# Transformer stack of feed-forward, differential and grouped attention, and mixer layers

A Trainium2 kernel in Tile, and a series of changes to it. Each change is traced through the code, then its result is given.

Each layer is a phase whose last product, `contract`, leaves sums in PSUM tiles tagged `ps`; a residual step then adds them to the token rows `h`. Each `mm3` product is three float32r matmuls on `hi` and `lo` parts, which ScalarE and VectorE split off into tiles of the `ws` or arena pools. While `contract` runs its last rows, the next phase's `enter` queues normalisation (`stats`), transposes into `xT` (`turn`) and its own first products (`lead`). Each queued step carries a modelled due time, and `issue` calls the steps in the order of those times. That order is the order in which the code is traced, so it alone decides whether a read of `xT` comes after its write; Tile derives semaphores and slots from it.

## The inputs

The reference program's inputs, by name, type and shape:

~~~text
x: float32 [1, 256, 1024]
c: float32 [1, 1024]
ctx: float32 [1, 256, 1024]
c_ctx: float32 [1024]
ada_w: float32 [2, 1024, 9216]
ada_b: float32 [2, 9216]
norm_g: float32 [2, 6, 1024]
ffn_w_in: float32 [2, 2, 1024, 5632]
ffn_w_out: float32 [2, 2, 2816, 1024]
da_w_in: float32 [1, 1024, 3072]
da_lambda: float32 [1, 4, 64]
da_subln: float32 [1, 128]
da_w_out: float32 [1, 1024, 1024]
ga_w_in: float32 [1, 1024, 1536]
ga_q_norm: float32 [1, 128]
ga_k_norm: float32 [1, 128]
ga_w_out: float32 [1, 1024, 1024]
mla_w_in: float32 [0, 1024, 416]
mla_q_norm: float32 [0, 256]
mla_kv_norm: float32 [0, 128]
mla_w_uq: float32 [0, 256, 1536]
mla_w_ukv: float32 [0, 128, 2048]
mla_w_out: float32 [0, 1024, 1024]
swa_w_in: float32 [0, 1024, 1280]
swa_sink: float32 [0, 16]
swa_w_out: float32 [0, 1024, 1024]
norm_ffn1_2: float32 [1, 1024]
ffn1_gate_2: float32 [1, 1024, 2816]
ffn1_up_2: float32 [1, 1024, 2816]
ffn1_down_2: float32 [1, 2816, 1024]
norm_mix_2: float32 [1, 1024]
w_in_2: float32 [1, 1024, 5888]
w_up_a_2: float32 [1, 256, 1024]
w_up_b_2: float32 [1, 512, 1024]
w_out_2: float32 [1, 1024, 1024]
norm_ffn2_2: float32 [1, 1024]
ffn2_gate_2: float32 [1, 1024, 2816]
ffn2_up_2: float32 [1, 1024, 2816]
ffn2_down_2: float32 [1, 2816, 1024]
norm_final_2: float32 [1024]
~~~

## The kernel

This version passes the check below. Parts that the changes do not touch are left out, as marked.

~~~python
from contextlib import ExitStack
import concourse.bass as bass
import concourse.tile as tile
from concourse import mybir
from concourse._compat import with_exitstack
F32 = mybir.dt.float32
F32R = mybir.dt.float32r
AF = mybir.ActivationFunctionType
ALU = mybir.AluOpType
AX = mybir.AxisListType
P = 128
D = 1024
KB = D // P
S = 256
DFF = 2816
NJ = DFF // P
EPS = 1e-6
GA_SCALE = 128.0 ** -0.5
N_RAW = 5
N_WS = 8
N_SCR = 6
N_ARENA = 34
class Split:
    def __init__(self, pool, tag, name, nblk, width):
        self.width = width
        self.kpu = 1024 // width
        n = -(-nblk // self.kpu)
        self.hi = [pool.tile([P, self.kpu, width], F32R, tag=tag, name=f"{name}_h{i}") for i in range(n)]
        self.lo = [pool.tile([P, self.kpu, width], F32R, tag=tag, name=f"{name}_l{i}") for i in range(n)]
    def at(self, which, k, c0=0, c1=None):
        u = (self.hi if which == 0 else self.lo)[k // self.kpu]
        return u[:, k % self.kpu, c0:(self.width if c1 is None else c1)]
# ... lines 33 to 35 left out
    def __init__(self):
        self.todo = []
    def add(self, due, fn):
        self.todo.append((due, len(self.todo), fn))
    def steps(self, due, steps):
        for dt, fn in steps:
            self.add(due + dt, fn)
    def issue(self):
        for _, _, fn in sorted(self.todo, key=lambda x: x[:2]):
            fn()
class Kern:
    def __init__(self, ctx, tc, a):
# ... lines 48 to 50 left out
        ep = lambda **kw: ctx.enter_context(tc.tile_pool(**kw))
# ... lines 52 to 60 left out
    def nm(self, s):
        self.n += 1
        return f"{s}{self.n}"
    def ps(self):
        return self.psp.tile([P, 512], F32, tag="ps", name=self.nm("ps"))
    def unit(self, shape, dt=F32):
        return self.ar.tile(shape, dt, tag="u", name=self.nm("u"))
    def scr(self, shape):
        return self.scrp.tile(shape, F32, tag="scr", name=self.nm("scr"))
    def small(self, n):
        return self.sm.tile([P, n], F32, tag=f"sm{n}", name=self.nm("sm"))
    def asplit(self, nblk, width):
        return Split(self.ar, "u", self.nm("s"), nblk, width)
    def split(self, hi, lo, src):
        self.nc.scalar.activation(hi, src, AF.Copy)
        self.nc.vector.tensor_tensor(lo, src, hi.bitcast(F32), ALU.subtract)
    def split_scaled(self, hi, lo, src, scale):
        self.nc.scalar.activation(hi, src, AF.Copy, scale=scale)
        self.nc.vector.scalar_tensor_tensor(lo, src, scale, hi.bitcast(F32), ALU.mult, ALU.subtract)
    def mm3(self, out, lhi, llo, rhi, rlo, start, stop):
        mm = self.nc.tensor.matmul
        mm(out, lhi, rhi, start=start, stop=False)
        mm(out, lhi, rlo, start=False, stop=False)
        mm(out, llo, rhi, start=False, stop=stop)
    def wdma(self, src, shape):
        raw = self.rawp.tile(shape, F32, tag="raw", name=self.nm("raw"))
        self.nc.sync.dma_start(raw, src)
        return raw
    def wsplit(self, raw, arena=False):
        shape = raw.shape
        if arena:
            hi, lo = self.unit(shape, F32R), self.unit(shape, F32R)
        else:
            hi = self.wsp.tile(shape, F32R, tag="ws", name=self.nm("wh"))
            lo = self.wsp.tile(shape, F32R, tag="ws", name=self.nm("wl"))
        self.split(hi, lo, raw)
        return hi, lo
    def wload(self, src, shape, arena=False):
        return self.wsplit(self.wdma(src, shape), arena)
    def wdma256(self, w, c0):
        return [
            self.wdma(w[512 * x:512 * x + 512, c0:c0 + 256].rearrange("(k p) c -> p k c", p=P), [P, 4, 256])
            for x in range(2)
        ]
    def wcols(self, w, c0, nk=KB):
        return self.wload(w[:, c0:c0 + P].rearrange("(k p) c -> p k c", p=P), [P, nk, P])
    def wrows(self, w, k, arena=False):
        return self.wload(w[k * P:(k + 1) * P, :], [P, D], arena)
    def wpair(self, w, kp, c0, n=512):
        return self.wload(
            w[kp * 256:(kp + 1) * 256, c0:c0 + n].rearrange("(k p) c -> p k c", p=P), [P, 2, n]
        )
    def setup(self):
        nc, a, cp = self.nc, self.a, self.cp
        self.ident = cp.tile([P, P], F32, name="ident")
        nc.sync.dma_start(self.ident, a["k_ident"])
        self.junk = cp.tile([P, 512], mybir.dt.bfloat16, name="junk")
        self.mhalf = cp.tile([P, 1], F32, name="mhalf")
        nc.vector.memset(self.mhalf, -0.5)
        cc = cp.tile([16, P], F32, name="cc")
        nc.sync.dma_start(cc[0:8, :], a["c"].rearrange("b (k p) -> (b k) p", p=P))
        nc.sync.dma_start(cc[8:16, :], a["c_ctx"].rearrange("(k p) -> k p", p=P))
        pt = self.ps()
        nc.tensor.transpose(pt[:, 0:16], cc, self.ident[0:16, 0:16])
        self.sc = cp.tile([P, KB, 32], F32, name="sc")
        nc.vector.memset(self.sc, 0.0)
        nc.scalar.activation(
            self.sc[:, :, 0:2], pt[:, 0:16].rearrange("p (s k) -> p k s", s=2), AF.Silu
        )
        self.adab = [self.cols(a["ada_b"][0].rearrange("(k p) -> k p", p=P), 72, "adab0")]
        self.ng = self.cols(a["norm_g"].rearrange("l n (k p) -> (l n k) p", p=P), 96, "ng")
        self.mods = [cp.tile([P, 72, 2], F32, name=f"mods{i}") for i in range(2)]
        self.amod = [cp.tile([P, 3, 2, KB], F32, name=f"amod{i}") for i in range(2)]
        self.gmod = [cp.tile([P, 3, 2, KB], F32, name=f"gmod{i}") for i in range(2)]
        self.sel = cp.tile([P, 2, 2], F32, name="sel")
        iv = self.ident.rearrange("p (h q r) -> p h q r", h=2, q=2)
        nc.vector.tensor_tensor(self.sel, iv[:, 0, :, 0:2], iv[:, 1, :, 0:2], ALU.add)
    def setup_late(self):
        nc, a, cp = self.nc, self.a, self.cp
        self.adab.append(self.cols(a["ada_b"][1].rearrange("(k p) -> k p", p=P), 72, "adab1"))
        n2 = cp.tile([24, P], F32, name="n2")
        for i, nme in enumerate(("norm_ffn1_2", "norm_mix_2", "norm_ffn2_2")):
            nc.scalar.dma_start(n2[8 * i:8 * i + 8, :], a[nme].rearrange("b (k p) -> (b k) p", p=P))
        self.n2 = self.cols(None, 24, "n2c", rows=n2)
    def cols(self, src, n, name, rows=None):
        nc = self.nc
        if rows is None:
            rows = self.scr([n, P])
            nc.scalar.dma_start(rows, src)
        pt = self.ps()
        nc.tensor.transpose(pt[:, 0:n], rows, self.ident[0:n, 0:n])
        t = self.cp.tile([P, n], F32, name=name)
        nc.vector.tensor_copy(t, pt[:, 0:n])
        return t
    def ada_group(self, i, gi):
        nc = self.nc
        w = self.a["ada_w"][i]
        ng = 4 if gi < 4 else 2
        pm = self.ps()
        for k in range(KB):
            for h in range(ng // 2):
                raw = self.rawp.tile([P, D], F32, tag="raw", name=self.nm("ada"))
# ... lines 163 to 192 left out
    def fill(self, n=1):
        while n and self.pending:
            if next(self.pending[0], self) is self:
                self.pending.pop(0)
            else:
                n -= 1
    def mod_a(self, i, j):
        for s in range(2):
            m = 3 * j + 1
            self.nc.vector.scalar_tensor_tensor(
                self.amod[i][:, j, s, :], self.mods[i][:, m * 8:m * 8 + 8, s], 1.0,
                self.ng[:, (6 * i + 2 * j) * 8:(6 * i + 2 * j) * 8 + 8], ALU.add, ALU.mult,
            )
    def mod_g(self, i, j):
        for s in range(2):
            m = 3 * j + 2
            self.nc.vector.scalar_tensor_tensor(
                self.gmod[i][:, j, s, :], self.mods[i][:, m * 8:m * 8 + 8, s],
                1.0 if j == 1 else 0.5,
                self.ng[:, (6 * i + 2 * j + 1) * 8:(6 * i + 2 * j + 1) * 8 + 8], ALU.mult, ALU.mult,
            )
# ... lines 214 to 225 left out
    def half_squares(self, src, ss):
        self.nc.scalar.activation(self.junk, src, AF.Square, scale=1.0 / 32, accum_out=ss)
    def rstd(self, ss):
        nc = self.nc
        v, r = self.small(1), self.small(1)
        nc.vector.scalar_tensor_tensor(v, ss[:, 0:1], EPS, ss[:, 1:2], ALU.add, ALU.add)
        nc.gpsimd.tensor_tensor(r, v, self.mhalf, ALU.pow)
        return r
    def rstd_of(self, ss, n, width):
        nc = self.nc
        v = self.small(width)
        nc.vector.tensor_scalar(v, ss, 1.0 / n, EPS, ALU.mult, ALU.add)
        r = self.small(width)
        nc.gpsimd.tensor_tensor(r, v, self.mhalf[:, 0:1].to_broadcast([P, width]), ALU.pow)
        return r
    def gated(self, h, y, g, half):
        nc = self.nc
        st = Rec()
        st.yg = []
        def products(k):
            if k == 0:
                st.ss = self.small(2)
            t = self.scr([P, 512])
            nc.vector.tensor_tensor(t, y[k], g[:, k * 512:(k + 1) * 512], ALU.mult)
            self.half_squares(y[k], st.ss[:, k:k + 1])
            st.yg.append(t)
        def stat():
            st.r = self.rstd(st.ss)
        def add():
            for k in range(2):
                sl = slice(k * 512, (k + 1) * 512)
                nc.vector.scalar_tensor_tensor(h[:, sl], st.yg[k], st.r, h[:, sl], ALU.mult, ALU.add)
        return [(-half, lambda: products(0)), (0.0, lambda: products(1)), (0.8, stat), (1.6, add)], 2.4, 0.6
    def plain(self, h, y, half, w=0.5):
        def add(k):
            sl = slice(k * 512, (k + 1) * 512)
            self.nc.vector.scalar_tensor_tensor(h[:, sl], y[k], w, h[:, sl], ALU.mult, ALU.add)
        return [(-half, lambda: add(0)), (0.0, lambda: add(1))], 0.2, half
    def begin(self, lT, nk, nt, w, tail):
        c = Rec()
        c.lT, c.nk, c.nt, c.w, c.tail = lT, nk, nt, w, tail
        c.y = [None] * nt
        c.ws = {}
        c.done = set()
        return c
    def load_rows(self, c, ks, arena=False):
        for kk in ks:
            c.ws[kk] = self.wrows(c.w, kk, arena)
    def piece(self, c, t, ks, halves=(0, 1)):
        if c.y[t] is None:
            c.y[t] = [self.ps(), self.ps()]
        for hf in halves:
            sl = slice(hf * 512, (hf + 1) * 512)
            for k in ks:
                hi, lo = c.ws[k]
                self.mm3(c.y[t][hf], c.lT.at(0, k, t * P, (t + 1) * P), c.lT.at(1, k, t * P, (t + 1) * P),
                         hi[:, sl], lo[:, sl], k == 0, k == c.nk - 1)
                c.done.add((t, k))
    def contract(self, c, residual, nxt):
        nk, nt, tail = c.nk, c.nt, c.tail
        for k0 in range(0, nk - tail, 2):
            if k0 not in c.ws:
                self.load_rows(c, (k0, k0 + 1))
            for t in range(nt):
                if (t, k0) not in c.done:
                    self.piece(c, t, (k0, k0 + 1))
        ks = range(nk - tail, nk)
        self.load_rows(c, ks, arena=True)
        o = Order()
        step = 0.216 * 6 * tail
        for t in range(nt):
            for hf in range(2):
                o.add(step * (t + hf / 2), lambda t=t, hf=hf: self.piece(c, t, ks, (hf,)))
        done = []
        for t in range(nt):
            steps, took, half = residual(t, c.y[t], step / 2)
            o.steps(step * (t + 1) + 0.2, steps)
            done.append((step * (t + 1) + 0.2 + took, half))
        nxt.enter(o, done, step * nt)
        o.issue()
    def to_features(self, out_hi, out_lo, src, nb, scale=1.0):
        pt = self.ps().rearrange("p (b t) -> p b t", t=P)
        for b in range(nb):
            self.nc.tensor.transpose(pt[:, b, :], src[:, b * P:(b + 1) * P], self.ident)
        self.split_scaled(out_hi, out_lo, pt[:, 0:nb, :], scale)
    def transposed_probs(self, pT, p, t, nk):
        pt = self.ps().rearrange("p (b t) -> p b t", t=P)
        for b in range(nk):
            self.nc.tensor.transpose(pt[:, b, :], p[:, b * P:(b + 1) * P], self.ident)
        sl = slice(t * P, (t + 1) * P)
        self.split(pT[0][:, 0:nk, sl], pT[1][:, 0:nk, sl], pt[:, 0:nk, :])
    def pipeline(self, items, stages, lags):
        for step in range(len(items) + max(x for x in lags if x is not None)):
            for fn, lag in zip(stages, lags):
                if lag is None:
                    fn(step)
                elif 0 <= step - lag < len(items):
                    fn(items[step - lag])
class Phase:
    T = S
    def __init__(self, k):
        self.k = k
        self.nc = k.nc
        self.a = k.a
        self.nt = self.T // P
    def scale(self, s):
        raise NotImplementedError
    def bias(self, s):
        return None
    def stats(self, t, half=0.0):
        k, h = self.k, self.h[t]
        st = Rec()
        def squares(hf):
            if hf == 0:
                st.ss = k.small(2)
            k.half_squares(h[:, hf * 512:(hf + 1) * 512], st.ss[:, hf:hf + 1])
        def rstd():
            st.r = k.rstd(st.ss)
        def rows():
            self.xn[t] = k.unit([P, D])
            for hf in range(2):
                sl = slice(hf * 512, (hf + 1) * 512)
                self.nc.vector.tensor_scalar(self.xn[t][:, sl], h[:, sl], st.r, None, ALU.mult)
        return [(-half, lambda: squares(0)), (0.0, lambda: squares(1)), (0.8, rstd), (1.5, rows)], 2.2
    def turn(self, tiles, blocks):
        nc, k = self.nc, self.k
        w = P * len(tiles)
        s = tiles[0] // 2
        pt = k.ps()[:, 0:len(blocks) * w].rearrange("p (b t) -> p b t", t=w)
        for q, b in enumerate(blocks):
            for x, t in enumerate(tiles):
                nc.tensor.transpose(pt[:, q, x * P:(x + 1) * P], self.xn[t][:, b * P:(b + 1) * P], k.ident)
        A, B = self.scale(s), self.bias(s)
        c0 = tiles[0] * P
        for q, b in enumerate(blocks):
            hi, lo = self.xT.at(0, b, c0, c0 + w), self.xT.at(1, b, c0, c0 + w)
            if B is None:
                k.split_scaled(hi, lo, pt[:, q, :], A[:, b:b + 1])
            else:
                f = k.scr([P, w])
                nc.scalar.activation(f, pt[:, q, :], AF.Identity, scale=A[:, b:b + 1], bias=B[:, b:b + 1])
                nc.vector.tensor_copy(hi, f)
                nc.vector.tensor_tensor(lo, f, hi.bitcast(F32), ALU.subtract)
    def enter(self, o, done, t_end):
        self.xT = self.k.asplit(KB, self.T)
        self.xn = [None] * self.nt
        ready = []
        for t in range(self.nt):
            steps, took = self.stats(t, done[t][1])
            o.steps(done[t][0], steps)
            ready.append(done[t][0] + took)
        self.ready = ready
        if self.T == 512:
            for s in range(2):
                for kk in range(4):
                    o.add(ready[2 * s + 1] + 0.9 * kk,
                          lambda s=s, kk=kk: self.turn((2 * s, 2 * s + 1), (2 * kk, 2 * kk + 1)))
        else:
            for t in range(2):
                for kk in range(2):
                    o.add(ready[t] + 0.9 * kk, lambda t=t, kk=kk: self.turn((t,), range(4 * kk, 4 * kk + 4)))
        self.lead(o, t_end)
    def lead(self, o, t_end):
        pass
    def columns(self, p, w, t0, t1):
        hi, lo = w
        for b in range(KB):
            self.k.mm3(p[:, t0:t1], hi[:, b, :], lo[:, b, :],
                       self.xT.at(0, b, t0, t1), self.xT.at(1, b, t0, t1), b == 0, b == KB - 1)
    def tokens(self, pp, w, kp, tiles, n=512):
        hi, lo = w
        for t in tiles:
            for q in range(2):
                b = 2 * kp + q
                self.k.mm3(pp[t][:, 0:n], self.xT.at(0, b, t * P, (t + 1) * P), self.xT.at(1, b, t * P, (t + 1) * P),
                           hi[:, q, :], lo[:, q, :], b == 0, b == KB - 1)
class Modulated(Phase):
    def __init__(self, k, i, j):
        self.i, self.j = i, j
        super().__init__(k)
    def scale(self, s):
        return self.k.amod[self.i][:, self.j, s, :]
    def bias(self, s):
        m = 3 * self.j
        return self.k.mods[self.i][:, m * 8:m * 8 + 8, s]
    def gates(self):
        self.g = [self.k.bcast_rows(self.k.gmod[self.i][:, self.j, s, :]) for s in range(self.nout // 2)]
    def residual(self, t, y, half):
        return self.k.gated(self.h[t], y, self.g[t // 2], half)
class Ffn:
    def next_pair(self, q, jp):
        k = self.k
        w, c0 = (self.wg, self.wu)[q]
        self.w[q] = [k.wsplit(x) for x in k.wdma256(w, c0 + jp * 256)]
        self.p[q] = [k.ps(), k.ps()]
    def lead(self, o, t_end):
        if self.T == S:
            return self.lead_tokens(o, t_end)
        k = self.k
        self.begun = S
        self.w = [None, None]
        self.p = [[None, None] for _ in range(2)]
        def dma(q):
            if q == 0:
                self.raw = [None, None]
            w, c0 = (self.wg, self.wu)[q]
            self.raw[q] = k.wdma256(w, c0)
        def split(q):
            self.w[q] = [k.wsplit(x) for x in self.raw[q]]
            self.p[q] = [k.ps(), k.ps()]
        for q in range(2):
            o.add(t_end - 10 + q, lambda q=q: dma(q))
            o.add(t_end - 5 + 4 * q, lambda q=q: split(q))
            for c in range(2):
                o.add(t_end + 5.2 * q + 2.6 * c, lambda q=q, c=c: self.half(q, c, 0, S))
    def lead_tokens(self, o, t_end):
        k = self.k
        self.w, self.p = [None, None], [[None, None] for _ in range(2)]
        self.tw, raw, self.tok = {}, {}, {}
        parts = [(0, 0), (0, 1), (1, 0)]
        def dma(jp, q):
            w, c0 = (self.wg, self.wu)[q]
            raw[jp, q] = k.wdma256(w, c0 + jp * 256)
        def split(jp, q):
            self.tw[jp, q] = [k.wsplit(x, arena=jp > 0) for x in raw[jp, q]]
        for n, (jp, q) in enumerate(parts):
            o.add(t_end - 15 + 2.6 * n, lambda jp=jp, q=q: dma(jp, q))
            o.add(t_end - 14 + 2.6 * n, lambda jp=jp, q=q: split(jp, q))
            for t in range(2):
                at = (t_end, self.ready[1] + 1.9)[t]
                o.add(at + 2.6 * n, lambda jp=jp, q=q, t=t: self.token_half(jp, q, t))
    def token_half(self, jp, q, t):
        if q == 0:
            self.tok[jp, t] = self.k.ps()
        p = self.tok[jp, t][:, 256 * q:256 * q + 256]
        for b in range(KB):
            hi, lo = self.tw[jp, q][b // 4]
            self.k.mm3(p, self.xT.at(0, b, t * P, (t + 1) * P), self.xT.at(1, b, t * P, (t + 1) * P),
                       hi[:, b % 4, :], lo[:, b % 4, :], b == 0, b == KB - 1)
    def token_post(self, jp, t):
        k, nc = self.k, self.nc
        p = self.tok[jp, t]
        sg, hf = k.scr([P, 256]), k.scr([P, 256])
        nc.scalar.activation(sg, p[:, 0:256], AF.Silu)
        nc.vector.tensor_tensor(hf, sg, p[:, 256:512], ALU.mult)
        def turn():
            u, b0, sl = 2 * jp // 4, 2 * jp % 4, slice(t * P, (t + 1) * P)
            k.to_features(self.hT.hi[u][:, b0:b0 + 2, sl], self.hT.lo[u][:, b0:b0 + 2, sl], hf, 2)
        return turn
    def half(self, q, c, t0, t1):
        p = self.p[q][c]
        for b in range(KB):
            hi, lo = self.w[q][b // 4]
            cc = slice(c * P, (c + 1) * P)
            self.k.mm3(p[:, t0:t1], hi[:, b % 4, cc], lo[:, b % 4, cc],
                       self.xT.at(0, b, t0, t1), self.xT.at(1, b, t0, t1), b == 0, b == KB - 1)
    def post(self, j, pg, pu):
        k, T = self.k, self.T
        sg = k.scr([P, T])
        self.nc.scalar.activation(sg, pg[:, 0:T], AF.Silu)
        hf = k.scr([P, T])
        self.nc.vector.tensor_tensor(hf, sg, pu[:, 0:T], ALU.mult)
        k.split(self.hT.at(0, j), self.hT.at(1, j), hf)
    def body(self, nxt):
        k, T = self.k, self.T
# ... lines 491 to 508 left out
        for jp in range(first, NJ // 2):
            t0 = self.begun if jp == 0 else 0
            for q in range(2):
                p = self.p[q]
                for c in range(2):
                    if t0 < T:
                        self.half(q, c, t0, T)
                    if jp:
                        k.fill(self.fills)
# ... lines 518 to 525 left out
        if self.gates:
            self.gates()
        k.contract(k.begin(self.hT, NJ, self.nt, self.wd, 4 if self.nt == 4 else 6), self.residual, nxt)
class ModFfn(Ffn, Modulated):
    fills = 0
    def __init__(self, k, i, j, T):
        self.T = T
        super().__init__(k, i, j)
        self.nout = self.nt
        w = self.a["ffn_w_in"][i, j // 2]
        self.wg, self.wu, self.wd = (w, 0), (w, DFF), self.a["ffn_w_out"][i, j // 2]
class FirstFfn(ModFfn):
    fills = 1
    def start(self):
# ... lines 540 to 546 left out
        for t in range(4):
            nc.sync.dma_start(self.h[t], (a["x"] if t < 2 else a["ctx"])[0, (t % 2) * P:(t % 2 + 1) * P, :])
        mod = []
        w = [None, None]
        def dma_mod(b):
            mod.append([
                k.wdma(a["ada_w"][0, :, q * D + b * P:q * D + (b + 1) * P].rearrange("(k p) c -> p k c", p=P),
                       [P, KB, P]) for q in range(2)])
        def dma_w(x):
            w[x] = [k.wdma(src[512 * x:512 * x + 512, c0:c0 + 256].rearrange("(k p) c -> p k c", p=P), [P, 4, 256])
                    for src, c0 in (self.wg, self.wu)]
        def split_w(x):
            for q in range(2):
                self.w[q][x] = k.wsplit(w[x][q])
        def mod_products(b):
            pm = k.ps()
            for kk in range(KB):
                for q in range(2):
                    g = 32 * (2 * (kk % 2) + q)
                    nc.tensor.matmul(pm[g:g + 32, 0:P], k.sc[:, kk, :], mod[b][q][:, kk, :],
                                     start=kk < 2, stop=kk >= KB - 2)
            ms = k.scr([P, P])
            nc.scalar.activation(ms, pm[:, 0:P], AF.Copy)
# ... lines 570 to 578 left out
        def turn_in(b):
            pt = k.ps()
            for t in range(4):
                nc.tensor.transpose(pt[:, t * P:(t + 1) * P], self.xn[t][:, b * P:(b + 1) * P], k.ident)
            return pt
        def modulate(b, pt):
            f = k.scr([P, self.T])
            for s in range(2):
                sl = slice(s * S, (s + 1) * S)
                nc.scalar.activation(f[:, sl], pt[:, sl], AF.Identity,
                                     scale=self.scale(s)[:, b:b + 1], bias=self.bias(s)[:, b:b + 1])
            hi, lo = self.xT.at(0, b), self.xT.at(1, b)
            nc.vector.tensor_copy(hi, f)
            nc.vector.tensor_tensor(lo, f, hi.bitcast(F32), ALU.subtract)
        def products(b, q):
            for c in range(2):
                hi, lo = self.w[q][b // 4]
                cc = slice(c * P, (c + 1) * P)
                k.mm3(self.p[q][c], hi[:, b % 4, cc], lo[:, b % 4, cc], self.xT.at(0, b), self.xT.at(1, b),
                      b == 0, b == KB - 1)
        dma_mod(0)
# ... lines 600 to 608 left out
        for b in range(KB + 1):
            if b < KB:
                pm, ms = mod_products(b)
                nt = turn_in(b)
            if b == 0:
                split_w(0)
            if b:
                products(b - 1, 0)
            if b < KB:
                mod_columns(b, pm, ms)
                modulate(b, nt)
            if b == 2:
                dma_w(1)
# ... lines 622 to 625 left out
            if b:
                products(b - 1, 1)
class PlainFfn(Ffn, Phase):
    fills = 0
    def __init__(self, k, n, wg, wu, wd):
        super().__init__(k)
        self.n = n
        self.wg, self.wu, self.wd = (wg, 0), (wu, 0), wd
    def scale(self, s):
        return self.k.n2[:, 8 * self.n:8 * self.n + 8]
    gates = None
    def residual(self, t, y, half):
        return self.k.plain(self.h[t], y, half)
class DiffAttention(Modulated):
    T = 512
    nout = 4
    def block(self, part, h, r):
        r.part, r.h = part, h
        r.w = self.k.wcols(self.w, part * 1024 + h * P)
        r.p = self.k.ps()
    def lead(self, o, t_end):
        self.w = self.a["da_w_in"][0]
        self.setup(o, t_end)
        self.started = []
        for n, (h, part) in enumerate(((0, 0), (0, 1), (1, 0), (1, 1))):
            r = Rec()
            self.started.append(r)
            o.add(t_end - 8 + 2.6 * n, lambda r=r, h=h, part=part: self.block(part, h, r))
            o.add(t_end + 2.6 * n, lambda r=r: self.columns(r.p, r.w, 0, S))
    def setup(self, o, t_end):
        nc, k, a = self.nc, self.k, self.a
        def consts():
            lam = k.scr([P, 256])
            nc.sync.dma_start(lam, a["da_lambda"].rearrange("b f d -> b (f d)").to_broadcast([P, 256]))
            pr = k.scr([P, 2, 64])
            lv = lam.rearrange("p (a b d) -> p a b d", a=2, b=2)
            nc.vector.tensor_tensor(pr, lv[:, :, 0, :], lv[:, :, 1, :], ALU.mult)
            ls, le = k.small(2), k.small(2)
            nc.vector.tensor_reduce(ls, pr, AX.X, ALU.add)
            nc.scalar.activation(le, ls, AF.Exp)
            self.nlam = k.cp.tile([P, 1], F32, name="nlam")
            nc.vector.tensor_tensor(self.nlam, le[:, 1:2], le[:, 0:1], ALU.subtract)
            lam_init = 0.8 - 0.6
            nc.vector.tensor_scalar(self.nlam, self.nlam, -lam_init, None, ALU.add)
            self.sub = k.cp.tile([P, 1], F32, name="subln")
            nc.sync.dma_start(self.sub, a["da_subln"].rearrange("b d -> d b"))
            nc.vector.tensor_scalar(self.sub, self.sub, 1.0 - lam_init, None, ALU.mult)
            self.onesc = k.cp.tile([P, 1], F32, name="onesc")
            nc.vector.memset(self.onesc, 1.0)
            self.rt = k.unit([P, 3, S])
            nc.sync.dma_start(self.rt, a["k_rope64"])
        self.consts = consts
    def rope_in(self, r):
        nc, k = self.nc, self.k
        r.dst = k.unit([P, 2, 512], F32R)
        r.x = k.scr([P, S])
        nc.scalar.activation(r.x, r.p[:, 0:S], AF.Copy)
        sc = 0.125 if r.part == 0 else 1.0
        k.split_scaled(r.dst[:, 0, S:512], r.dst[:, 1, S:512], r.p[:, S:512], sc)
    def rope_out(self, r):
# ... lines 686 to 690 left out
        nc.vector.tensor_tensor(f, f, r.x, ALU.add)
        sc = 0.125 if r.part == 0 else 1.0
        k.split_scaled(r.dst[:, 0, 0:S], r.dst[:, 1, 0:S], f, sc)
    def body(self, nxt):
        nc, k, a = self.nc, self.k, self.a
        h = self.h
        hd = k.dp.tile([4, P, D], F32, name="h_spill")
# ... lines 698 to 701 left out
        for r in self.started:
            self.columns(r.p, r.w, S, 512)
            self.rope_in(r)
            blocks[r.h][r.part] = r
        v = [[k.unit([P, 2, 512], F32R) for _ in range(4)] for _ in range(2)]
        for half in range(2):
            pp = [k.ps() for _ in range(4)]
            for kp in range(4):
                self.tokens(pp, k.wpair(self.w, kp, 2048 + half * 512), kp, range(4))
                if half == 0:
                    self.rope_out(self.started[kp])
            for t in range(4):
                k.split(v[0][2 * half + t // 2][:, t % 2, :], v[1][2 * half + t // 2][:, t % 2, :], pp[t])
        self.oT = k.asplit(8, 512)
        todo = []
        late = []
        for hh in range(2, 8):
            for part in range(2):
                r = Rec()
                blocks[hh][part] = r
                def first(r=r, hh=hh, part=part):
                    self.block(part, hh, r)
                    self.columns(r.p, r.w, 0, S)
                def second(r=r):
                    self.columns(r.p, r.w, S, 512)
                    self.rope_in(r)
                    late.append(lambda: self.rope_out(r))
                todo += [first, second]
        items = []
        for hh in range(8):
            for s in range(2):
                g = Rec()
                g.h, g.s = hh, s
                g.k0, g.nk = (0, 4) if s == 0 else (2, 2)
                for tt in range(2):
                    it = Rec()
                    it.g, it.tt = g, tt
                    items.append(it)
        def scores(it):
# ... lines 741 to 744 left out
            w = g.nk * P
            q, kk = [blocks[g.h][x].dst for x in range(2)]
            e = k.unit([P, 2, 512])
            nm, den, r = k.small(2), k.small(2), k.small(2)
            for sb in range(2):
                pr = slice(64 * sb, 64 * sb + 64)
                sc = k.ps()
                tq, tk = slice(t * P, (t + 1) * P), slice(g.k0 * P, 512)
                k.mm3(sc[:, 0:w], q[pr, 0, tq], q[pr, 1, tq], kk[pr, 0, tk], kk[pr, 1, tk], True, True)
                nc.vector.tensor_reduce(nm[:, sb:sb + 1], sc[:, 0:w], AX.X, ALU.max, negate=True)
                nc.scalar.activation(e[:, sb, 0:w], sc[:, 0:w], AF.Exp,
                                     bias=nm[:, sb:sb + 1], accum_out=den[:, sb:sb + 1])
# ... lines 757 to 762 left out
        def turn(it):
            g = it.g
            if it.tt == 0:
                g.pT = [k.unit([P, 4, S], F32R) for _ in range(2)]
            k.transposed_probs(g.pT, it.pm, it.tt, g.nk)
# ... lines 768 to 792 left out
        def outs(it):
# ... lines 794 to 802 left out
            c = slice(g.s * S, (g.s + 1) * S)
            k.split(self.oT.at(0, g.h)[:, c], self.oT.at(1, g.h)[:, c], of)
        def between(step):
            if late:
                late.pop(0)()
            if todo:
                todo.pop(0)()
            k.fill(1 if step % 8 else 2)
            for fn in ahead.get(step, ()):
                fn()
        c = k.begin(self.oT, 8, 4, a["da_w_out"][0], 4)
        ahead = {
            24: [lambda: k.load_rows(c, (0, 1))],
            26: [lambda: k.load_rows(c, (2, 3))],
            28: [lambda: k.piece(c, 3, (0, 1))],
            30: [lambda: k.piece(c, 3, (2, 3))],
            32: [self.gates, lambda: k.piece(c, 2, (0, 1))],
            33: [lambda: k.piece(c, 2, (2, 3))],
            34: [lambda: k.piece(c, 1, (0, 1))],
            35: [lambda: k.piece(c, 1, (2, 3))],
        }
        k.pipeline(items, (scores, between, turn, values, square_sums, outs), (0, None, 1, 2, 3, 4))
        k.fill(99)
        for t in range(4):
            h[t] = k.unit([P, D])
            nc.sync.dma_start(h[t], hd[t])
        nxt.h = h
        k.contract(c, self.residual, nxt)
class GroupedAttention(Modulated):
    T = 512
    nout = 2
    def lead(self, o, t_end):
        k = self.k
        self.w = self.a["ga_w_in"][0]
        self.pq = [[None] * 2 for _ in range(2)]
        self.rope_tables(o, t_end)
        def piece(kp):
            if kp == 0:
                self.pq[0] = [k.ps() for _ in range(2)]
            self.tokens(self.pq[0], self.wq[kp], kp, range(2))
        self.wq = [None] * 4
        for kp in range(4):
            def load(kp=kp):
                self.wq[kp] = k.wpair(self.w, kp, 0)
            o.add(t_end - 8 + 2.6 * kp, load)
            o.add(t_end + 2.6 * kp, lambda kp=kp: piece(kp))
    def rope_tables(self, o, t_end):
        nc, k, a = self.nc, self.k, self.a
        def load():
            self.rt = k.unit([P, 2, 2, P])
            nc.sync.dma_start(self.rt, a["k_rope128"])
            self.gn = k.unit([P, 2, P])
            nc.sync.dma_start(self.gn[:, 0, :], a["ga_q_norm"].to_broadcast([P, P]))
            nc.sync.dma_start(self.gn[:, 1, :], a["ga_k_norm"].to_broadcast([P, P]))
        def fold():
            rt, gn = self.rt, self.gn
            self.tabs = tabs = k.unit([P, 2, 2, 2, P])
            sw = lambda x: x.rearrange("p (e two) -> p e two", two=2)
            for qk in range(2):
                for t in range(2):
                    nc.vector.tensor_tensor(tabs[:, qk, t, 0, :], rt[:, t, 0, :], gn[:, qk, :], ALU.mult)
                    for par in range(2):
                        nc.vector.tensor_tensor(
                            sw(tabs[:, qk, t, 1, :])[:, :, par], sw(rt[:, t, 1, :])[:, :, par],
                            sw(gn[:, qk, :])[:, :, 1 - par], ALU.mult)
        self.fold = fold
        o.add(t_end - 8, load)
    def rope(self, dst, src, tabs, nh):
        nc, k = self.nc, self.k
# ... lines 872 to 883 left out
    def heads(self, p, t, qk, nh):
# ... lines 885 to 893 left out
        if t < 2:
            self.rope(tok, xn, (self.tabs[:, qk, t, 0, :], self.tabs[:, qk, t, 1, :]), nh)
        else:
            nc.vector.tensor_tensor(tok.rearrange("p (h d) -> p h d", d=P), xn.rearrange("p (h d) -> p h d", d=P),
                                    self.gn[:, 1:2, :].to_broadcast([P, nh, P]), ALU.mult)
        return tok
    def body(self, nxt):
# ... lines 901 to 904 left out
        def q_heads(c, t):
            tok = self.heads(self.pq[c][t], t, 0, 4)
            sl = slice(t * P, (t + 1) * P)
            return lambda: k.to_features(qT.hi[c][:, :, sl], qT.lo[c][:, :, sl], tok, 4, GA_SCALE)
        def k_heads(pp, t):
            tok = self.heads(pp[t], t, 1, 2)
            sl = slice(t * P, (t + 1) * P)
            return lambda: k.to_features(kT.hi[0][:, :, sl], kT.lo[0][:, :, sl], tok, 2)
        self.fold()
        pk = [k.ps() for _ in range(4)]
        todo = []
        for kp in range(4):
            self.tokens(pk, k.wpair(self.w, kp, 1024), kp, range(4))
            if kp < 2:
                todo.append(q_heads(0, kp))
            else:
                todo.pop(0)()
        self.pq[1] = [k.ps() for _ in range(2)]
        for kp in range(4):
            t = kp
            self.tokens(self.pq[1], k.wpair(self.w, kp, 512), kp, range(2))
            k.split(v[0][:, t, :], v[1][:, t, :], pk[t][:, 256:512])
            todo.append(k_heads(pk, t))
            if kp >= 1:
                todo.pop(0)()
        todo.pop(0)()
# ... lines 931 to 940 left out
        def scores(it):
            g, t = it.g, it.t
            sc = k.ps()
            k.mm3(sc, qT.at(0, g.x, t * P, (t + 1) * P), qT.at(1, g.x, t * P, (t + 1) * P),
                  kT.at(0, g.kv), kT.at(1, g.kv), True, True)
            nm, den, r = k.small(1), k.small(1), k.small(1)
            nc.vector.tensor_reduce(nm, sc, AX.X, ALU.max, negate=True)
            it.e = k.unit([P, 512])
            nc.scalar.activation(it.e, sc, AF.Exp, bias=nm, accum_out=den)
            nc.vector.reciprocal(r, den)
            if t == 0:
                nc.scalar.activation(it.e, it.e, AF.Copy, scale=r)
            else:
                nc.vector.tensor_scalar(it.e, it.e, r, None, ALU.mult)
        def between(step):
            if more and step >= 1:
                more.pop(0)()
        def turn(it):
            g = it.g
            if it.t == 0:
                g.pT = [k.unit([P, 4, S], F32R) for _ in range(2)]
            k.transposed_probs(g.pT, it.e, it.t, 4)
# ... lines 963 to 975 left out
class HybridMixer(Phase):
    def scale(self, s):
        return self.k.n2[:, 8:16]
    def residual(self, t, y, half):
        return self.k.plain(self.h[t], y, half, 0.5)
    def project(self, c0):
        p = self.k.ps()
        self.columns(p, self.k.wcols(self.w, c0), 0, S)
        return p[:, 0:S]
    def lead(self, o, t_end):
        self.w = self.a["w_in_2"][0]
        self.first = []
        def load():
            self.pats = [self.k.unit([P, 2, 2, S]) for _ in range(2)]
            for x in range(2):
                self.nc.sync.dma_start(self.pats[x], self.a["k_pats"][:, 2 * x:2 * x + 2])
            self.first.append(self.k.wcols(self.w, 2304))
        o.add(t_end - 6, load)
# ... lines 994 to 1023 left out
        def turn(it):
            hd, t = it.hd, it.t
            nk = t + 1
            if t == 0:
                hd.pT = [k.unit([P, 2, 2, S], F32R) for _ in hd.grp]
            for g in range(len(hd.grp)):
                pt = k.ps().rearrange("p (b t) -> p b t", t=P)
                for b in range(nk):
                    nc.tensor.transpose(pt[:, b, :], it.e[:, g, b * P:(b + 1) * P], k.ident)
                sl = slice(t * P, (t + 1) * P)
                k.split(hd.pT[g][:, 0, 0:nk, sl], hd.pT[g][:, 1, 0:nk, sl], pt[:, 0:nk, :])
# ... lines 1035 to 1050 left out
    def body(self, nxt):
        nc, k, a, h = self.nc, self.k, self.a, self.h
        w = self.w
        hd = k.dp.tile([2, P, D], F32, name="h_spill2")
# ... lines 1055 to 1075 left out
        def vt(dst, n):
            return [[z[n // 4][:, (n % 4) * 2 + b, :] for b in range(2)] for z in dst]
# ... lines 1078 to 1090 left out
        def every(n=1):
            for _ in range(n):
                if todo:
                    todo.pop(0)()
# ... lines 1095 to 1106 left out
        def up(wsrc, nk, y, x):
            hi, lo = k.wcols(wsrc, x * P, nk)
            p = k.ps()
            for b in range(nk):
                k.mm3(p[:, 0:S], hi[:, b, :], lo[:, b, :], y.at(0, b), y.at(1, b), b == 0, b == nk - 1)
            return p[:, 0:S]
        def gate(c0, x, dst):
            nc.scalar.activation(dst, self.project(c0 + x * P), AF.Tanh, scale=0.5)
        def gated_b(x):
            th = k.scr([P, S])
            gate(4864, x, th)
            nc.vector.scalar_tensor_tensor(fb[x // 4][:, x % 4, :], th, 1.0, up(a["w_up_b_2"][0], 4, yb, x),
                                           ALU.add, ALU.mult)
# ... lines 1120 to 1148 left out
class Final(Phase):
    def enter(self, o, done, t_end):
        nc, k, a = self.nc, self.k, self.a
        def load():
            self.g = k.unit([P, D])
            nc.sync.dma_start(self.g, a["norm_final_2"].rearrange("(b d) -> b d", b=1).to_broadcast([P, D]))
        o.add(t_end - 8, load)
        for t in range(2):
            st = Rec()
            def squares(hf, t=t, st=st):
                if hf == 0:
                    st.ss = k.small(2)
                k.half_squares(self.h[t][:, hf * 512:(hf + 1) * 512], st.ss[:, hf:hf + 1])
# ... lines 1162 to 1170 left out
    def body(self, nxt):
        pass
# ... lines 1173 to 1196 left out
def tile_hybrid_stack(ctx: ExitStack, tc: tile.TileContext, a: dict):
    run(Kern(ctx, tc, a))
def constants():
    import numpy as np
    f4 = np.float32
    def rope(rot, by_features=False):
        rows = S // 64
        row = np.repeat(np.arange(rows), 64).astype(f4)
        col = np.tile(np.arange(64), rows).astype(f4)
# ... lines 1206 to 1211 left out
        if by_features:
            swap = np.zeros((P, S), f4)
            swap[np.arange(P), np.arange(P) ^ 1] = 1.0
            return np.ascontiguousarray(
                np.stack([np.tile(cs.T, (2, 1)), np.tile(sn.T, (2, 1)), swap], axis=1))
# ... lines 1217 to 1230 left out
_INS = [
# ... lines 1232 to 1238 left out
def kernel(**inputs):
# ... lines 1240 to 1248 left out
    for name, arr in data.items():
        arrays[f"in_{name}_dram"] = arr
        aps[name] = nc.dram_tensor(
            f"in_{name}_dram", arr.shape, _mybir.dt.from_np(arr.dtype), kind="ExternalInput"
        ).ap()
    aps["out"] = nc.dram_tensor("out_0_dram", (1, S, D), _mybir.dt.float32, kind="ExternalOutput").ap()
# ... lines 1255 to 1259 left out
~~~

## The check

Each version is built for the chip and then run in the instruction-level simulator with its race detector on. The run must end, and the outputs must be finite and agree with the reference within bounds. A version can fail by a data race (a PSUM bank conflict among them), a semaphore race, a deadlock, NaN or inf, wrong values, a read of memory that it has not written, or a refusal by the build. The simulator fills memory that was never written with NaN and refuses most reads of bytes that still belong to an earlier tile. Tile gives a tile its slot at its first write; tiles of one tag take their slots in the order in which the code first writes them, while other ready work may be reordered; a deadlock over slots is found when the kernel is built.

## Change 1, to the kernel above

~~~diff
--- before.py
+++ after.py
@@ -255,12 +255,12 @@
             for k in range(2):
                 sl = slice(k * 512, (k + 1) * 512)
                 nc.vector.scalar_tensor_tensor(h[:, sl], st.yg[k], st.r, h[:, sl], ALU.mult, ALU.add)
-        return [(-half, lambda: products(0)), (0.0, lambda: products(1)), (0.8, stat), (1.6, add)], 2.4, 0.6
+        return [(-half, lambda: products(0)), (0.0, lambda: products(1)), (1.6, stat), (2.6, add)], 3.9, 0.6
     def plain(self, h, y, half, w=0.5):
         def add(k):
             sl = slice(k * 512, (k + 1) * 512)
             self.nc.vector.scalar_tensor_tensor(h[:, sl], y[k], w, h[:, sl], ALU.mult, ALU.add)
-        return [(-half, lambda: add(0)), (0.0, lambda: add(1))], 0.2, half
+        return [(-half, lambda: add(0)), (0.0, lambda: add(1))], 0.8, half
     def begin(self, lT, nk, nt, w, tail):
         c = Rec()
         c.lT, c.nk, c.nt, c.w, c.tail = lT, nk, nt, w, tail
@@ -346,7 +346,7 @@
             for hf in range(2):
                 sl = slice(hf * 512, (hf + 1) * 512)
                 self.nc.vector.tensor_scalar(self.xn[t][:, sl], h[:, sl], st.r, None, ALU.mult)
-        return [(-half, lambda: squares(0)), (0.0, lambda: squares(1)), (0.8, rstd), (1.5, rows)], 2.2
+        return [(-half, lambda: squares(0)), (0.0, lambda: squares(1)), (1.0, rstd), (1.8, rows)], 2.8
     def turn(self, tiles, blocks):
         nc, k = self.nc, self.k
         w = P * len(tiles)
@@ -374,11 +374,12 @@
             steps, took = self.stats(t, done[t][1])
             o.steps(done[t][0], steps)
             ready.append(done[t][0] + took)
+        self.go = max(t_end, ready[self.nt // 2 - 1] + (4.2 if self.T == 512 else 1.9))
         self.ready = ready
         if self.T == 512:
             for s in range(2):
                 for kk in range(4):
-                    o.add(ready[2 * s + 1] + 0.9 * kk,
+                    o.add(ready[2 * s + 1] + 1.4 * (1 - s) + 0.9 * kk,
                           lambda s=s, kk=kk: self.turn((2 * s, 2 * s + 1), (2 * kk, 2 * kk + 1)))
         else:
             for t in range(2):
@@ -437,7 +438,7 @@
             o.add(t_end - 10 + q, lambda q=q: dma(q))
             o.add(t_end - 5 + 4 * q, lambda q=q: split(q))
             for c in range(2):
-                o.add(t_end + 5.2 * q + 2.6 * c, lambda q=q, c=c: self.half(q, c, 0, S))
+                o.add(self.go + 5.2 * q + 2.6 * c, lambda q=q, c=c: self.half(q, c, 0, S))
     def lead_tokens(self, o, t_end):
         k = self.k
         self.w, self.p = [None, None], [[None, None] for _ in range(2)]
@@ -452,7 +453,7 @@
             o.add(t_end - 15 + 2.6 * n, lambda jp=jp, q=q: dma(jp, q))
             o.add(t_end - 14 + 2.6 * n, lambda jp=jp, q=q: split(jp, q))
             for t in range(2):
-                at = (t_end, self.ready[1] + 1.9)[t]
+                at = (self.go, self.ready[1] + 1.9)[t]
                 o.add(at + 2.6 * n, lambda jp=jp, q=q, t=t: self.token_half(jp, q, t))
     def token_half(self, jp, q, t):
         if q == 0:
@@ -845,7 +846,7 @@
             def load(kp=kp):
                 self.wq[kp] = k.wpair(self.w, kp, 0)
             o.add(t_end - 8 + 2.6 * kp, load)
-            o.add(t_end + 2.6 * kp, lambda kp=kp: piece(kp))
+            o.add(self.go + 2.6 * kp, lambda kp=kp: piece(kp))
     def rope_tables(self, o, t_end):
         nc, k, a = self.nc, self.k, self.a
         def load():
~~~

This change lengthens the modelled times of `gated`, `plain` and `stats`, delays first-half `turn` calls at `T == 512`, and starts the leads of `Ffn` and `GroupedAttention` at a new `self.go`. Two things are to be checked: whether `turn` writes every `xT` block before the `columns` calls of `DiffAttention.lead` read it, and whether `scr` tiles in `st.yg`, held until `add`, leave slots for `turn`.

A `contract` over four tiles with a tail of 4 has `step = 0.216 * 6 * tail` = 5.184, so `t_end` is 20.736. Tile 1 is done at 10.368 + 0.2 + 3.9 = 14.468, and `stats` adds 2.8: `ready[1]` is 17.268. With `1.4 * (1 - s)` the first-half `turn` calls are due at 18.668, 19.568, 20.468 and 21.368. `DiffAttention.lead` still queues `self.columns(r.p, r.w, 0, S)` at `t_end + 2.6 * n`, which is 20.736 for n = 0. `columns` runs `for b in range(KB)`, so it reads columns 0 to `S` of blocks 6 and 7, and those are written only by the `turn` due at 21.368. `issue` sorts by due time, so the read is traced first.

`N_SCR = 6`. Tile 2's `st.yg` pair ends at its `add`, 18.352, before the first `turn`. Tile 3's pair lives from 18.344 to 23.536, and each `turn` finishes its two `f` tiles inside the call. At most four are live, so slots suffice.

The first `columns` call therefore reads the last `xT` units with no write behind them, over bytes of an earlier tile.

Verdict: it reads memory that it has not written, or goes out of bounds.

Result: the version read memory that it had not written, or went out of bounds.

~~~text
RuntimeError: Attempt to read data for sbuf tensor s447_h3_2862 (id: 415) accessed memory that's potentially conflicting with
  - s94_h5_598 (line 28, id: 103)
~~~

## Change 2, to the kernel above

~~~diff
--- before.py
+++ after.py
@@ -255,12 +255,12 @@
             for k in range(2):
                 sl = slice(k * 512, (k + 1) * 512)
                 nc.vector.scalar_tensor_tensor(h[:, sl], st.yg[k], st.r, h[:, sl], ALU.mult, ALU.add)
-        return [(-half, lambda: products(0)), (0.0, lambda: products(1)), (0.8, stat), (1.6, add)], 2.4, 0.6
+        return [(-half, lambda: products(0)), (0.0, lambda: products(1)), (1.6, stat), (2.6, add)], 3.9, 0.6
     def plain(self, h, y, half, w=0.5):
         def add(k):
             sl = slice(k * 512, (k + 1) * 512)
             self.nc.vector.scalar_tensor_tensor(h[:, sl], y[k], w, h[:, sl], ALU.mult, ALU.add)
-        return [(-half, lambda: add(0)), (0.0, lambda: add(1))], 0.2, half
+        return [(-half, lambda: add(0)), (0.0, lambda: add(1))], 0.8, half
     def begin(self, lT, nk, nt, w, tail):
         c = Rec()
         c.lT, c.nk, c.nt, c.w, c.tail = lT, nk, nt, w, tail
@@ -346,7 +346,7 @@
             for hf in range(2):
                 sl = slice(hf * 512, (hf + 1) * 512)
                 self.nc.vector.tensor_scalar(self.xn[t][:, sl], h[:, sl], st.r, None, ALU.mult)
-        return [(-half, lambda: squares(0)), (0.0, lambda: squares(1)), (0.8, rstd), (1.5, rows)], 2.2
+        return [(-half, lambda: squares(0)), (0.0, lambda: squares(1)), (1.0, rstd), (1.8, rows)], 2.8
     def turn(self, tiles, blocks):
         nc, k = self.nc, self.k
         w = P * len(tiles)
@@ -452,7 +452,7 @@
             o.add(t_end - 15 + 2.6 * n, lambda jp=jp, q=q: dma(jp, q))
             o.add(t_end - 14 + 2.6 * n, lambda jp=jp, q=q: split(jp, q))
             for t in range(2):
-                at = (t_end, self.ready[1] + 1.9)[t]
+                at = (max(t_end, self.ready[0] + 1.9), self.ready[1] + 1.9)[t]
                 o.add(at + 2.6 * n, lambda jp=jp, q=q, t=t: self.token_half(jp, q, t))
     def token_half(self, jp, q, t):
         if q == 0:
~~~

This change lengthens the modelled times of `gated`, `plain` and `stats`, and starts the first tile's `token_half` at the later of `t_end` and `self.ready[0] + 1.9`. Two things are to be checked: whether at `T == 512` every first-half `turn` is issued before the lead products at `t_end` read `xT`, and whether both `turn` calls of tile 0 precede its `token_half` at `T == S`.

At `T == 512` the preceding `contract` has four tiles and a tail of 4: `step` is 5.184 and `t_end` is 20.736. Tile 1 leaves `gated` at 10.368 + 0.2 + 3.9 = 14.468, and `stats` takes 2.8, so `ready[1]` is 17.268. The `turn` calls for `s` = 0 are due at 17.268, 18.168, 19.068 and 19.968. The lead products of `Ffn`, `DiffAttention` and `GroupedAttention` begin at 20.736, so all eight blocks are written 0.768 before the first read.

At `T == S` a tail of 6 gives `step` 7.776 and `t_end` 15.552. After `gated`, `ready[0]` is 7.776 + 0.2 + 3.9 + 2.8 = 14.676. Tile 0's `turn` calls come at 14.676 for blocks 0 to 3 and at 15.576 for blocks 4 to 7; the second is later than `t_end`. `token_half` reads all `KB` blocks, yet it is due at `max(t_end, self.ready[0] + 1.9)` = 16.576. Since 1.9 exceeds 0.9, both writes precede it for any `ready[0]`, and tile 1 keeps the same margin from `self.ready[1] + 1.9`.

Verdict: it passes the check.

Result: the version passed the check.

## Change 3, on top of change 2

~~~diff
--- before.py
+++ after.py
@@ -374,11 +374,12 @@
             steps, took = self.stats(t, done[t][1])
             o.steps(done[t][0], steps)
             ready.append(done[t][0] + took)
+        self.go = max(t_end, ready[self.nt // 2 - 1] + (4.2 if self.T == 512 else 1.9))
         self.ready = ready
         if self.T == 512:
             for s in range(2):
                 for kk in range(4):
-                    o.add(ready[2 * s + 1] + 0.9 * kk,
+                    o.add(ready[2 * s + 1] + 1.4 * (1 - s) + 0.9 * kk,
                           lambda s=s, kk=kk: self.turn((2 * s, 2 * s + 1), (2 * kk, 2 * kk + 1)))
         else:
             for t in range(2):
@@ -437,7 +438,7 @@
             o.add(t_end - 10 + q, lambda q=q: dma(q))
             o.add(t_end - 5 + 4 * q, lambda q=q: split(q))
             for c in range(2):
-                o.add(t_end + 5.2 * q + 2.6 * c, lambda q=q, c=c: self.half(q, c, 0, S))
+                o.add(self.go + 5.2 * q + 2.6 * c, lambda q=q, c=c: self.half(q, c, 0, S))
     def lead_tokens(self, o, t_end):
         k = self.k
         self.w, self.p = [None, None], [[None, None] for _ in range(2)]
@@ -452,7 +453,7 @@
             o.add(t_end - 15 + 2.6 * n, lambda jp=jp, q=q: dma(jp, q))
             o.add(t_end - 14 + 2.6 * n, lambda jp=jp, q=q: split(jp, q))
             for t in range(2):
-                at = (max(t_end, self.ready[0] + 1.9), self.ready[1] + 1.9)[t]
+                at = (self.go, self.ready[1] + 1.9)[t]
                 o.add(at + 2.6 * n, lambda jp=jp, q=q, t=t: self.token_half(jp, q, t))
     def token_half(self, jp, q, t):
         if q == 0:
@@ -651,7 +652,7 @@
             r = Rec()
             self.started.append(r)
             o.add(t_end - 8 + 2.6 * n, lambda r=r, h=h, part=part: self.block(part, h, r))
-            o.add(t_end + 2.6 * n, lambda r=r: self.columns(r.p, r.w, 0, S))
+            o.add(self.go + 2.6 * n, lambda r=r: self.columns(r.p, r.w, 0, S))
     def setup(self, o, t_end):
         nc, k, a = self.nc, self.k, self.a
         def consts():
@@ -845,7 +846,7 @@
             def load(kp=kp):
                 self.wq[kp] = k.wpair(self.w, kp, 0)
             o.add(t_end - 8 + 2.6 * kp, load)
-            o.add(t_end + 2.6 * kp, lambda kp=kp: piece(kp))
+            o.add(self.go + 2.6 * kp, lambda kp=kp: piece(kp))
     def rope_tables(self, o, t_end):
         nc, k, a = self.nc, self.k, self.a
         def load():
~~~

This change delays first-half `turn` calls by 1.4 at `T == 512` and starts the lead products of `Ffn`, `DiffAttention` and `GroupedAttention` at a new `self.go`. Two things are to be checked: whether `self.go` falls after the last `turn` writing the `xT` blocks those products read, and whether `ps` and `ws` tiles awaiting the later products leave slots for the writes issued before them.

For four tiles and a tail of 4, `step` is 5.184, `t_end` 20.736 and `ready[1]` 10.368 + 0.2 + 3.9 + 2.8 = 17.268. The first-half `turn` calls fall at 18.668, 19.568, 20.468 and 21.368, the last one after `t_end`. `self.go` is max(20.736, 17.268 + 4.2) = 21.468, and all three leads now start there, so blocks 6 and 7 are written first. At `T == S`, `self.go` is `ready[0]` + 1.9 or later, against a second `turn` at `ready[0]` + 0.9.

Each of these leads splits eight `ws` tiles, equal to `N_WS = 8`; in `DiffAttention` they come in pairs at 12.736, 15.336, 17.936 and 20.536. `contract` put its tail rows in the arena, and the reads of its earlier rows were issued before, so no ninth `ws` write waits. In PSUM, `products` last reads `y[3]` at 18.344 and 20.936. From 21.468 the leads hold at most four `ps` tiles, and a `turn` adds one that it reads at once. Five is below the eight `y` tiles that `contract` holds together, which the Trainium skill's PSUM page gives as all the banks.

Verdict: it passes the check.

Result: the version passed the check.

## Change 4, on top of change 2

~~~diff
--- before.py
+++ after.py
@@ -255,7 +255,7 @@
             for k in range(2):
                 sl = slice(k * 512, (k + 1) * 512)
                 nc.vector.scalar_tensor_tensor(h[:, sl], st.yg[k], st.r, h[:, sl], ALU.mult, ALU.add)
-        return [(-half, lambda: products(0)), (0.0, lambda: products(1)), (1.6, stat), (2.6, add)], 3.9, 0.6
+        return [(-half, lambda: products(0)), (0.0, lambda: products(1)), (0.8, stat), (1.6, add)], 2.4, 0.6
     def plain(self, h, y, half, w=0.5):
         def add(k):
             sl = slice(k * 512, (k + 1) * 512)
@@ -346,7 +346,7 @@
             for hf in range(2):
                 sl = slice(hf * 512, (hf + 1) * 512)
                 self.nc.vector.tensor_scalar(self.xn[t][:, sl], h[:, sl], st.r, None, ALU.mult)
-        return [(-half, lambda: squares(0)), (0.0, lambda: squares(1)), (1.0, rstd), (1.8, rows)], 2.8
+        return [(-half, lambda: squares(0)), (0.0, lambda: squares(1)), (0.8, rstd), (1.5, rows)], 2.2
     def turn(self, tiles, blocks):
         nc, k = self.nc, self.k
         w = P * len(tiles)
~~~

This change restores the shorter step times and durations of `gated` and `stats`, keeping the 0.8 duration of `plain` and the `max` start of `token_half`. Two things are to be checked: whether `squares` and `rows` in `stats` read `h` only after the `add` of `gated` or `plain` has updated it, and whether `turn` writes each `xT` block before `token_half` reads it.

Take X = `step * (t + 1) + 0.2`. `gated` issues `add` at X + 1.6 and reports 2.4 with a half of 0.6, so `stats` issues `squares(0)` at X + 1.8, `squares(1)` at X + 2.4 and `rows` at X + 3.9. `add` updates both halves of `h`, 0.2 before the first read. `plain` issues `add(0)` at X - half and `add(1)` at X, and reports 0.8 with the same half. `squares(0)` then comes at X + 0.8 - half, `squares(1)` at X + 0.8 and `rows` at X + 2.3, each after the `add` of the columns it reads.

At `T == S` with a tail of 6, `step` is 7.776 and `t_end` 15.552. After `gated`, `ready[0]` is 7.776 + 0.2 + 2.4 + 2.2 = 12.576, and tile 0's `turn` calls come at 12.576 and 13.476. After `plain` they come at 10.976 and 11.876. `token_half` for tile 0 is due at 15.552 in both cases, after blocks 0 to 3 and 4 to 7. With any other tail, `max(t_end, self.ready[0] + 1.9)` still puts it after both. Tile 1 turns at `ready[1]` and 0.9 later, while its products start 1.9 later.

Verdict: it passes the check.

Result: the version passed the check.

## Change 5, to the kernel above

~~~diff
--- before.py
+++ after.py
@@ -378,7 +378,7 @@
         if self.T == 512:
             for s in range(2):
                 for kk in range(4):
-                    o.add(ready[2 * s + 1] + 0.9 * kk,
+                    o.add(ready[2 * s + 1] + 1.4 * (1 - s) + 0.9 * kk,
                           lambda s=s, kk=kk: self.turn((2 * s, 2 * s + 1), (2 * kk, 2 * kk + 1)))
         else:
             for t in range(2):
~~~

This change issues the `turn` calls of the first two tiles 1.4 later when `T == 512`, leaving all other due times alone. Two things are to be checked: whether the last of those `turn` calls still precedes the lead products that read `xT` from `t_end`, and whether the `scr` tiles of `turn` find slots beside the `st.yg` tiles that `gated` holds until `add`.

Before a `T == 512` phase, `contract` has four tiles and a tail of 4, so `step` is 5.184 and `t_end` is 20.736. Tile 1 leaves `gated` at 10.368 + 0.2 + 2.4 = 12.968, and `stats` takes 2.2: `ready[1]` is 15.168. With the added 1.4 the four first-half `turn` calls are due at 16.568, 17.468, 18.368 and 19.268. The last one writes blocks 6 and 7 of tiles 0 and 1. The leads' first products are due at 20.736, so every block they read has been written 1.468 earlier in issue order.

`N_SCR = 6`. Tile 2's `st.yg` pair is written at 13.160 and 15.752 and last read by `add` at 17.352. The `turn` at 16.568 adds two `f` tiles, each written by `activation` and last read by the `subtract` inside the call, so four are live at most. The next `turn`, at 17.468, follows that `add`. Tile 3's pair is written at 18.344 and 20.936 and last read at 22.536; its first tile makes three beside the two `f` tiles of each `turn` at 18.368 and 19.268, and the second half's first `turn` comes at 25.536. Six slots cover every moment.

Verdict: it passes the check.

Result: the version passed the check.

## Change 6, on top of change 3

~~~diff
--- before.py
+++ after.py
@@ -438,7 +438,7 @@
             o.add(t_end - 10 + q, lambda q=q: dma(q))
             o.add(t_end - 5 + 4 * q, lambda q=q: split(q))
             for c in range(2):
-                o.add(self.go + 5.2 * q + 2.6 * c, lambda q=q, c=c: self.half(q, c, 0, S))
+                o.add(t_end + 5.2 * q + 2.6 * c, lambda q=q, c=c: self.half(q, c, 0, S))
     def lead_tokens(self, o, t_end):
         k = self.k
         self.w, self.p = [None, None], [[None, None] for _ in range(2)]
~~~

This change issues the `half` calls of `Ffn.lead` from `t_end` instead of `self.go`; the other leads keep `self.go`. Two things are to be checked: whether the `ps` tiles in `self.p` get slots without waiting on reads issued after their first writes, and whether all four first-half `turn` calls are issued before the first `half` reads `xT` over all `KB` blocks.

`split` creates the `ps` tiles of `self.p`, but their first writes are in `half`, at 20.736, 23.336, 25.936 and 28.536. The eight `y` tiles of the four-tile `contract` are read by `products`: all but `y[3][1]` by 18.344, and that one at 20.936. A `turn` reads its own `ps` tile inside the call. At 20.736 one `y` tile is still held; later at most four `self.p` tiles and one `turn` tile are. That is fewer than the eight banks `contract` filled, so no slot waits on a later read.

`step` is 5.184 and `t_end` 20.736. `ready[1]` is 10.368 + 0.2 + 3.9 + 2.8 = 17.268, and the version it starts from adds 1.4, so the first-half `turn` calls are due at 18.668, 19.568, 20.468 and 21.368. `half(0, 0, 0, S)` is due at 20.736 and runs `for b in range(KB)`. Its matmuls on blocks 6 and 7 are traced before the `turn` at 21.368, the first to write the `xT` units of those blocks. They read bytes that still belong to an earlier arena tile.

Verdict: it reads memory that it has not written, or goes out of bounds.

Result: the version read memory that it had not written, or went out of bounds.

~~~text
RuntimeError: Attempt to read data for sbuf tensor s1232_h3_6453 (id: 1053) accessed memory that's potentially conflicting with
  - u1185_6227 (line 67, id: 1018)
~~~
